# A change to a kernel

A Trainium2 kernel in Tile. Each change is traced through the code before it is run; then its result is given, and at the end why.

## The inputs

From the reference program:

~~~python
D_MODEL = 2048
BATCH = 1
SEQ = 256
DEPTH = 1
CHUNK = 64
D_BRANCH = D_MODEL // 2
HEAD_DIM = 64
RWKV_HEADS = D_BRANCH // HEAD_DIM
ATTN_HEADS = D_BRANCH // HEAD_DIM
LORA_DECAY = 64
LORA_ICLR = 64
DECAY_SCALE = 0.606531
PAST_CHUNKS = 8
PAST = PAST_CHUNKS * CHUNK
BAND = (PAST_CHUNKS + 1) * CHUNK
REL_CLIP = 256
N_BRANCH = 2
NORM_EPS = 1e-6
GN_EPS = 64e-5
IN_SIZES = (D_BRANCH,) * 8 + (D_MODEL,) * 2
D_IN = sum(IN_SIZES)
kernel_name = "hybrid_rwkv7_chunkattn_gated_block"
_first_inputs = setup_inputs
_narrow_inputs = setup_inputs
~~~

The reference program's inputs, by name, type and shape:

~~~text
x: float32 [1, 256, 2048]
pre_norm_g: float32 [1, 2048]
post_norm_g: float32 [1, 2048]
w_in: float32 [1, 2048, 12288]
mu_rkv: float32 [1, 3, 1024]
mu_wa: float32 [1, 2, 2048]
w0: float32 [1, 1024]
w1: float32 [1, 2048, 64]
w2: float32 [1, 64, 1024]
a0: float32 [1, 1024]
a1: float32 [1, 2048, 64]
a2: float32 [1, 64, 1024]
k_k: float32 [1, 1024]
k_a: float32 [1, 1024]
r_k: float32 [1, 16, 64]
ln_x_g: float32 [1, 1024]
ln_x_b: float32 [1, 1024]
rel_bias: float32 [1, 16, 513]
w_branch_rwkv: float32 [1, 1024, 2048]
w_branch_attn: float32 [1, 1024, 2048]
b_merge: float32 [1, 2, 2048]
w_out: float32 [1, 2048, 2048]
~~~

## The kernel

This version passes the check below. Parts that the changes do not touch are left out, as marked.

~~~python
from collections import deque
from contextlib import ExitStack
import concourse.bass as bass
import concourse.tile as tile
from concourse import mybir
from concourse.masks import make_identity
from concourse._compat import with_exitstack
F32 = mybir.dt.float32
F32R = mybir.dt.float32r
AF = mybir.ActivationFunctionType
ALU = mybir.AluOpType
AX = mybir.AxisListType
PSUM = bass.MemoryType.PSUM
DRAM = bass.MemoryType.DRAM
QF = 2
QB = 2
BQ = 2
BD = 1
NR = 3
NH = 4
NL = 4
ZI = 6
NWARM = 11
FIRST = ((0, 1), (1, 1), (2, 2))
ORDER = "q0 r2 v0 z0 v1 r6 r0 z2 q2 q4 q6 z4 r4 z6"
P = 128
D = 2048
DB = 1024
T = 256
C = 64
KT = D // P
KB = DB // P
DECAY = 0.606531
NORM_EPS = 1e-6
GN_EPS = 64e-5
V_PRE, V_MUW, V_MUA = 0, 16, 32
V_MUR, V_MUK, V_MUV = 48, 56, 64
V_A0, V_KK, V_KA, V_RK, V_LG, V_LB = 72, 80, 88, 96, 104, 112
NV = 120
H_A0, H_KA = 0, 8
O_R, O_K, O_V, O_ZR, O_Q, O_KA, O_VA, O_ZA, O_MR, O_MA = (
    0, 1024, 2048, 3072, 4096, 5120, 6144, 7168, 8192, 10240)
@with_exitstack
def kernel_body(ctx: ExitStack, tc, x, xt, vecs, w_in, wa1, w2, a2, w0, rel, w_br, w_ba, w_out, post_g, bm, out):
    nc = tc.nc
    PE, ACT, DVE, POOL = nc.tensor, nc.scalar, nc.vector, nc.gpsimd
    cp = ctx.enter_context(tc.tile_pool(name="cp", bufs=1))
    st = ctx.enter_context(tc.tile_pool(name="st", bufs=3))
    bg = ctx.enter_context(tc.tile_pool(name="bg", bufs=1))
    tp = ctx.enter_context(tc.tile_pool(name="tp", bufs=2))
    pm = ctx.enter_context(tc.tile_pool(name="pm", bufs=2, space=PSUM))
    ps = ctx.enter_context(tc.tile_pool(name="ps", bufs=4, space=PSUM))
    dr = ctx.enter_context(tc.tile_pool(name="dr", bufs=2, space=DRAM))
    def small(name):
        return ps.tile([P, 512], F32, tag="sm", name=name)
    def col(t, o):
        return t[:, o:o + 1]
    ahead = {}
    def queue(ins, go=True):
        e = ins.ins.engine
        if go and e in ahead:
            tc.add_manual_dep(ins.ins, ahead[e].name, mybir.DependencyInfo(
                mybir.DependencyClass.NoSync, mybir.DependencyReason.DATA), reason="queue")
        if go:
            ahead[e] = ins.ins
    def split(h, l, src, go=False):
        queue(ACT.activation(h, src, AF.Copy), go)
        queue(DVE.tensor_tensor(l, src, h.bitcast(F32), op=ALU.subtract), go)
    def w_tile(nm):
        return st.tile([P, 4, 256], F32, tag="raw", name=f"raw_{nm}", bufs=NR)
    def w_load(src, k0, c0, nm):
        t = w_tile(nm)
        nc.sync.dma_start(t, src[k0 * P:(k0 + 4) * P, c0:c0 + 256].rearrange("(k p) c -> p k c", p=P))
        return t
    def wide_chunks(src, c0, nm):
        def load(g):
            t = w_tile(f"{nm}{g}")
            nc.sync.dma_start(t.rearrange("p k c -> p (k c)").rearrange("p (k c) -> p k c", k=2),
                              src[g * 256:(g + 1) * 256, c0:c0 + 512].rearrange("(k p) c -> p k c", p=P))
            return t
        return [lambda g=g: load(g) for g in range(src.shape[0] // 256)]
    def chunks(src, ktiles, c0, nm):
        return [lambda g=g: w_load(src, g * 4, c0, f"{nm}{g}") for g in range(ktiles // 4)]
    vt = cp.tile([P, NV], F32, name="vt")
    nc.scalar.dma_start(vt, vecs)
    raw8 = bg.tile([P, 8, 4, 256], F32, tag="hth", name="raw8")
    hn = []
    hr = [bg.tile([P, n, 2, T], F32R, tag=t, name=f"hr_{t}") for t, n in (("A", 8), ("yrl", 4), ("yrh", 4))]
    xT = [bg.tile([P, 8, T], F32, tag=t, name=f"xT_{t}") for t in ("UV", "R")]
    xs2 = bg.tile([P, 4, T], F32, tag="bon", name="xs2")
    warm = cp.tile([P, 2], F32, name="warm")
    DVE.memset(warm, 1.0)
    ACT.activation(warm[:, 0:1], warm[:, 1:2], AF.Sqrt)
    wo = tp.tile([P, P], F32, tag="kk", name="wo")
# ... lines 95 to 98 left out
    def h_raw(k):
        t = hr[0][:, k] if k < 8 else hr[1 + (k - 8) // 4][:, k % 4]
        return t[:, 0, :], t[:, 1, :]
    def h_norm(k):
        return hn[0][:, k]
    def first_raw(g):
        def f(wh, wl):
            xg = xT[g // 2][:, (g % 2) * 4:(g % 2) * 4 + 4, :]
            raw = raw8[:, 2 * g]
            for k, n in FIRST if g == 0 else ((0, 4),):
                rows = slice((4 * g + k) * P, (4 * g + k + n) * P)
                queue(nc.sync.dma_start(xg[:, k:k + n, :], xt[rows, :].rearrange("(k p) t -> p k t", p=P)))
                queue((nc.sync if g else nc.scalar).dma_start(raw[:, k:k + n, :], w_in[rows, O_K:O_K + 256].rearrange("(k p) c -> p k c", p=P)))
            for k, n in FIRST if g == 0 else ((0, 4),):
                for i in range(k, k + n):
                    kk = 4 * g + i
                    hk = h_raw(kk)
                    queue(ACT.activation(hk[0], xg[:, i, :], AF.Copy, scale=col(vt, V_PRE + kk)), not g)
                    queue(DVE.scalar_tensor_tensor(hk[1], xg[:, i, :], col(vt, V_PRE + kk), hk[0].bitcast(F32),
                                                   op0=ALU.mult, op1=ALU.subtract), not g)
                split(wh[:, k:k + n, :], wl[:, k:k + n, :], raw[:, k:k + n, :], not g)
        f.whole = True
        return f
    def second_raw(g):
        def f(wh, wl):
            raw = raw8[:, 2 * g + 1]
            queue(nc.sync.dma_start(raw, w_in[g * 512:(g + 1) * 512, O_R:O_R + 256].rearrange("(k p) c -> p k c", p=P)))
            split(wh, wl, raw, not g)
            xg = xT[g // 2][:, (g % 2) * 4:(g % 2) * 4 + 4, :]
            if g == 0:
                queue(ACT.activation(xs2, xg, AF.Square))
            else:
                sq = bg.tile([P, 4, T], F32, tag=("v", "s", "v")[g - 1], name=f"xsq{g}")
                ACT.activation(sq, xg, AF.Square)
                DVE.tensor_tensor(xs2, xs2, sq, op=ALU.add)
        f.whole = True
        return f
    ident = cp.tile([P, P], F32, name="ident")
    make_identity(nc, ident)
    rones = tp.tile([P, 2, T], F32, tag="zs", name="rones", bufs=1)
    ones = rones[:, 1, 0:P]
    POOL.memset(ones, 1.0)
    onesb = cp.tile([P, P], F32, name="onesb")
# ... lines 142 to 144 left out
    onesr = cp.tile([P, P], F32R, name="onesr")
    DVE.tensor_copy(onesr, onesb)
    cen = cp.tile([P, P], F32, name="cen")
    DVE.scalar_tensor_tensor(cen, onesb, -1.0 / 64.0, ident, op0=ALU.mult, op1=ALU.add)
    eps = cp.tile([P, 3], F32, name="eps")
# ... lines 150 to 152 left out
    cum = cp.tile([P, 2, 65], F32, name="cum")
# ... lines 154 to 160 left out
    msk = cp.tile([P, 2, C], F32, name="msk")
    mtmp = tp.tile([P, 2, C], F32, tag="ta", name="mtmp")
# ... lines 163 to 166 left out
    m16 = cp.tile([P, C], F32, name="m16")
    POOL.memset(m16, 0.0)
    mt2 = tp.tile([P, C], F32, tag="ta", name="mt2")
# ... lines 170 to 175 left out
            POOL.affine_select(v, v, pattern=[[0, 16]], compare_op=ALU.is_ge, fill=0.0, base=o + b + 31, channel_multiplier=-1)
    DVE.tensor_copy(m16[64:128], mt2[64:128])
    om = cp.tile([P, 24], F32, name="om")
    DVE.tensor_scalar(om, vt[:, V_MUR:V_MUR + 24], -1.0, 1.0, op0=ALU.mult, op1=ALU.add)
    hv = cp.tile([P, 16], F32, name="hv")
    for o, v in ((H_A0, V_A0), (H_KA, V_KA)):
        DVE.tensor_scalar_mul(hv[:, o:o + 8], vt[:, v:v + 8], 0.5)
    side, back = deque(), deque()
    def step(d, n):
        while n > 0 and d:
            try:
                next(d[0])
                n -= 1
            except StopIteration:
                d.popleft()
    def pump(n):
        nonlocal turn
        turn += 1
        step(side, n)
        if turn % BD == 0:
            step(back, BQ)
    def drain():
        step(side, 10 ** 9)
        step(back, 10 ** 9)
    turn = 0
    plan = []
    def product(nm, raws, act, token_major, done=None, quota=1, before=None, wide=False, first=False):
        plan.append(dict(nm=nm, raws=raws, act=act, tm=token_major, done=done, quota=quota, before=before, wide=wide, first=first))
    def project(nm, c0, done, token_major=False, quota=1, **kw):
        product(nm, chunks(w_in, KT, c0, nm), kw.pop("act", h_norm), token_major, done, quota, **kw)
    def matmuls(acc, q, m, kk, k, wh, wl, first, last):
        a = q["act"](kk)
        ms = slice(m * P, (m + 1) * P)
        o = acc[:, m, 0:256]
        pair = not isinstance(a, tuple)
        if q["wide"]:
            wh, wl = (t.rearrange("p k c -> p (k c)").rearrange("p (k c) -> p k c", k=2) for t in (wh, wl))
# ... lines 213 to 218 left out
        else:
            ops = ((o, wh[:, k, ms], a[0]), (o, wh[:, k, ms], a[1]), (o, wl[:, k, ms], a[0]))
        for n, (d, u, v) in enumerate(ops):
            PE.matmul(d, u, v, start=first and n == 0, stop=last and n == len(ops) - 1)
    def run_plan():
        steps = [(q, g) for g in range(4) for q in plan[:2]] + [(q, g) for q in plan[2:] for g in range(len(q["raws"]))]
        parts = {}
        def prepare(n):
            q, g = steps[n]
            if q is plan[-1] and g == len(q["raws"]) - 1:
                wh = bg.tile([P, 4, 256], F32R, tag="v", name="wh_last")
                wl = bg.tile([P, 4, 256], F32R, tag="bon", name="wl_last")
            else:
                wh, wl = (st.tile([P, 4, 256], F32R, tag=t, name=f"{t}_{q['nm']}{g}", bufs=n) for t, n in (("wh", NH), ("wl", NL)))
# ... lines 233 to 235 left out
            else:
                split(wh, wl, raw())
            parts[n] = (wh, wl)
        ready = 0
        for n, (q, g) in enumerate(steps):
            while ready < len(steps) and ready <= n + 2:
                prepare(ready)
                ready += 1
            if g == 0:
                if q["before"]:
                    q["before"]()
                if q["first"]:
                    q["acc"] = small(f"acc_{q['nm']}").rearrange("p (m t) -> p m t", m=2)
                else:
                    q["acc"] = pm.tile([P, 2, 512], F32, tag="mm", name=f"acc_{q['nm']}")
            acc = q["acc"]
            ng = len(q["raws"])
            if q is plan[-1]:
                if g == ng - 1:
                    for m in range(2):
                        o = acc if not m else small("acc_last").unsqueeze(1).to_broadcast([P, 2, 512])
                        for kk in range(4 * ng):
                            matmuls(o, q, m, kk, kk % 4, *parts[n - ng + 1 + kk // 4], kk == 0, kk == 4 * ng - 1)
                        q["done"](o, m)
            elif q["wide"]:
                for m in range(2):
                    for k in range(2):
                        kk = 2 * g + k
                        matmuls(acc, q, m, kk, k, *parts[n], kk == 0, kk == 2 * ng - 1)
            else:
                if isinstance(q["act"](0), tuple) or q["tm"]:
                    cuts = [range(k, k + i) for k, i in FIRST] if n == 0 else (range(4),)
                else:
                    cuts = ()
                    wh, wl = parts[n]
                    for low in range(2):
                        for m in range(2):
                            for k in range(4):
                                a = q["act"](4 * g + k)
                                ms = slice(m * P, (m + 1) * P)
                                if low:
                                    PE.matmul(acc[:, m, 0:256], wl[:, k, ms], a[:, 0, :], start=False, stop=g == ng - 1 and k == 3)
                                else:
                                    PE.matmul(acc[:, m, :], wh[:, k, ms], a.rearrange("p n t -> p (n t)"), start=g == 0 and k == 0, stop=False)
                for ks in cuts:
                    for m in range(2):
                        for k in ks:
                            kk = 4 * g + k
                            one = q["first"]
                            matmuls(acc, q, m, kk, k, *parts[n], kk == 0 and (m == 0 or not one), kk == 4 * ng - 1 and (m == 1 or not one))
            if q is not plan[-1]:
                pump(q["quota"])
                if g == ng - 1 and q["done"]:
                    q["done"](acc)
    rbc = rones[:, 0, :]
    rb2 = rbc.unsqueeze(1).to_broadcast([P, 2, T])
    def norm_factor():
        DVE.tensor_tensor(xs2[:, 0:2, :], xs2[:, 0:2, :], xs2[:, 2:4, :], op=ALU.add)
        DVE.tensor_tensor(xs2[:, 0, :], xs2[:, 0, :], xs2[:, 1, :], op=ALU.add)
        pb = small("rb")
        PE.matmul(pb[:, :T], ones, xs2[:, 0, :], start=True, stop=True)
        ACT.activation(rbc, pb[:, :T], AF.Sqrt, scale=1.0 / D, bias=eps[:, 0:1])
        DVE.reciprocal(rbc, rbc)
    def normalise():
        hn.append(bg.tile([P, KT, 2, T], F32R, tag="hth", name="hn"))
        for g in range(4):
            xg = xT[g // 2][:, (g % 2) * 4:(g % 2) * 4 + 4, :]
            hg = hn[0][:, 4 * g:4 * g + 4]
            for i in range(4):
                DVE.scalar_tensor_tensor(xg[:, i, :], xg[:, i, :], col(vt, V_PRE + 4 * g + i), rbc, op0=ALU.mult, op1=ALU.mult)
            split(hg[:, :, 0, :], hg[:, :, 1, :], xg)
            yield
        RA.append(bg.tile([P, 2 * DB], F32, tag="R", name="RA"))
        nc.sync.dma_start(RA[0][64:128, DB:2 * DB], a2)
        POOL.memset(RA[0][0:64, DB:2 * DB], 0.0)
    def take(out, acc, raw=False):
        if raw:
            DVE.tensor_tensor(out, acc[:, :, 0:256], rb2, op=ALU.mult)
        else:
            ACT.activation(out, acc[:, :, 256:512], AF.Copy)
            DVE.tensor_tensor(out, acc[:, :, 0:256], out, op=ALU.add)
    w2e = bg.tile([65, DB], F32, tag="w2", name="w2e")
    RA = []
    zw = cp.tile([65, T], F32, name="zw")
    za = cp.tile([P, T], F32, name="za")
# ... lines 321 to 323 left out
    def lora_weights(q):
        if not q:
            ab = bg.tile([P, 8, 256], F32, tag="AB1", name="lab0")
            lab.extend((ab[:, 0:4], ab[:, 4:8]))
        else:
            lab.extend(bg.tile([P, 4, 256], F32, tag=t, name=f"lab_{t}") for t in ("Y", "s"))
        for g in (2 * q, 2 * q + 1):
            queue(nc.sync.dma_start(lab[g][:, :, 0:128], wa1[g * 512:(g + 1) * 512, :].rearrange("(k p) c -> p k c", p=P)))
    def lora_raw(g):
        def f(wh, wl):
            ab = lab[g]
            for n, o in ((0, V_MUW), (1, V_MUA)):
                mu = vt[:, o + 4 * g:o + 4 * g + 4].unsqueeze(2).to_broadcast([P, 4, 64])
                DVE.tensor_tensor(ab[:, :, 128 + 64 * n:192 + 64 * n], ab[:, :, 64 * n:64 * n + 64], mu, op=ALU.mult)
            split(wh, wl, ab)
        f.whole = True
        return f
    def lora_done(acc):
        sh = tp.tile([P, 2, T + 1], F32, tag="xs", name="lsh", bufs=2)
        POOL.memset(sh[:, :, 0:1], 0.0)
        take(sh[:, :, 1:T + 1], acc, True)
        t = tp.tile([P, T], F32, tag="ta", name="lz")
        DVE.tensor_tensor(t, sh[:, 0, 1:T + 1], sh[:, 1, 1:T + 1], op=ALU.subtract)
        DVE.tensor_tensor(t[0:64], t[0:64], sh[0:64, 1, 0:T], op=ALU.add)
        DVE.tensor_tensor(za[64:128], t[64:128], sh[64:128, 1, 0:T], op=ALU.add)
        ACT.activation(zw[0:64, :], t[0:64], AF.Tanh)
    yrt = []
    def yr(j):
        return yrt[0][:, j] if j < 4 else yrt[j // 2 - 1][:, j % 2]
    G = [None, None]
    HS = (slice(0, 64), slice(64, 128))
    SB = cp.tile([P, 4, 2, C], F32, name="SB")
    POOL.memset(SB, 0.0)
    def group_new(g):
        d = {}
        d["AB"] = [bg.tile([P, 2, 4, 4, C], F32, tag=(("AB0", "AB1"), ("yrl", "yrh"))[g][q], name=f"AB{g}{q}") for q in range(2)]
        d["v"] = bg.tile([P, 4, T], F32, tag="v", name=f"v{g}")
        d["bon"] = bg.tile([P, 4, T], F32, tag="bon", name=f"bon{g}")
        d["f"] = bg.tile([P, 4, 4], F32, tag="f", name=f"f{g}", bufs=2)
        d["s"] = bg.tile([P, 2, 512], F32, tag="s", name=f"s{g}")
        d["k"], d["r"] = {}, {}
        return d
    def group_decay(g):
        d = G[g]
        for i in range(2):
            p = small(f"lw{g}{i}")
            PE.matmul(p, zw[0:65, i * P:(i + 1) * P], w2e[0:65, g * 512:(g + 1) * 512], start=True, stop=True)
            ACT.activation(d["s"][:, i, :], p, AF.Tanh, scale=0.5)
            DVE.tensor_scalar(d["s"][:, i, :], d["s"][:, i, :], 0.5, 0.5, op0=ALU.mult, op1=ALU.add)
            yield
    def head_sums(sq, nm):
        hi, lo = (tp.tile([P, 2, T], F32R, tag="ta", name=f"{nm}{n}") for n in "hl")
        split(hi, lo, sq)
        p = small(nm)
        for n, t in enumerate((hi, lo)):
            PE.matmul(p, onesr, t.rearrange("p m t -> p (m t)"), start=n == 0, stop=n == 1)
        return p
    def duo_front(j0):
        g = j0 // 4
        d = G[g]
        q0 = j0 % 4
        qs = slice(q0, q0 + 2)
        k, r = d["k"][q0], d["r"][q0]
        if "A" not in d:
            d["A"] = bg.tile([P, 2, 4, 4, 2, C], F32, tag="A", name=f"A{g}")
            d["UV"] = bg.tile([P, 2, 4, 4, C], F32, tag="UV", name=f"UV{g}")
            for h in range(2):
                POOL.memset(d["UV"][HS[h], h], 0.0)
        AB, A, v, UV = d["AB"][q0 // 2], d["A"], d["v"], d["UV"]
        def ab(n, hs=slice(0, P)):
            return AB[hs, :, :, n, :].rearrange("p j c t -> p (j c) t")
        def ch(t, hs=slice(0, P)):
            return t[hs].rearrange("p j (c t) -> p (j c) t", c=4)
        sq = tp.tile([P, 2, T], F32, tag="kk", name=f"sq{j0}")
        for m in range(2):
            ACT.activation(sq[:, m, :], k[:, m, :], AF.Square, scale=col(vt, V_KK + j0 + m))
        pn = head_sums(sq, f"pn{j0}")
        rn = tp.tile([P, 2, T], F32, tag="rn", name=f"rn{j0}", bufs=1)
        ACT.activation(rn.rearrange("p m t -> p (m t)"), pn, AF.Sqrt)
        yield
        pp = tp.tile([P, 8, 65], F32, tag="pp", name=f"pp{j0}")
        iv = tp.tile([P, 8, C], F32, tag="iv", name=f"iv{j0}", bufs=1)
        ta = tp.tile([P, 2, T], F32, tag="ta", name=f"ta{j0}")
        for m in range(2):
            pc = small(f"pc{j0}{m}")
            for i in range(2):
                PE.matmul(pc[:, i * 130:(i + 1) * 130], d["s"][:, i, (q0 + m) * P:(q0 + m + 1) * P],
                          cum.rearrange("p c t -> p (c t)"), start=True, stop=True)
            pcv = pc[:, 0:260].rearrange("p (c t) -> p c t", c=4)
            ACT.activation(pp[:, 4 * m:4 * m + 4, :], pcv, AF.Exp, scale=-DECAY)
            ACT.activation(iv[:, 4 * m:4 * m + 4, :], pcv[:, :, 1:65], AF.Exp, scale=DECAY)
            pa = small(f"pa{j0}{m}")
            PE.matmul(pa[:, :T], RA[0][:, DB + (j0 + m) * P:DB + (j0 + m + 1) * P], za, start=True, stop=True)
            ACT.activation(ta[:, m, :], pa[:, :T], AF.Tanh, scale=0.5, bias=col(hv, H_A0 + j0 + m))
            yield
# ... lines 419 to 422 left out
        fr = tp.tile([P, 8], F32, tag="fr", name=f"fr{j0}")
        DVE.reciprocal(fr, pp[:, :, 0])
        frv = fr.rearrange("p (m c) -> p m c", m=2)
        ppv = pp.rearrange("p (m c) t -> p m c t", m=2)
        DVE.tensor_tensor(d["f"][:, qs, 0:3], frv[:, :, 1:4], ppv[:, :, 0:3, 64], op=ALU.mult)
        DVE.tensor_tensor(ab(1), ch(r), pp[:, :, 1:65], op=ALU.mult)
        yield
        kk = tp.tile([P, 2, T], F32, tag="kk", name=f"kk{j0}")
        for m in range(2):
            DVE.scalar_tensor_tensor(kk[:, m, :], k[:, m, :], col(vt, V_KK + j0 + m), rn[:, m, :], op0=ALU.mult, op1=ALU.mult)
        DVE.scalar_tensor_tensor(ab(0), ch(kk), -1.0, pp[:, :, 0:64], op0=ALU.mult, op1=ALU.mult)
        yield
        DVE.scalar_tensor_tensor(kk, ta, 1.0, kk, op0=ALU.add, op1=ALU.mult)
        for h in range(2):
            DVE.scalar_tensor_tensor(ab(2 + h, HS[h]), ch(kk, HS[h]), 0.5, iv[HS[h]], op0=ALU.mult, op1=ALU.mult)
        yield
        for m in range(2):
            DVE.tensor_scalar(ta[:, m, :], ta[:, m, :], 1.0, col(hv, H_KA + j0 + m), op0=ALU.subtract, op1=ALU.mult)
        DVE.scalar_tensor_tensor(k, ta, 1.0, k, op0=ALU.add, op1=ALU.mult)
        for h in range(2):
            DVE.tensor_tensor(ab(3 - h, HS[h]), ch(k, HS[h]), iv[HS[h]], op=ALU.mult)
        yield
        for m in range(2):
            DVE.scalar_tensor_tensor(r[:, m, :], r[:, m, :], col(vt, V_RK + j0 + m), k[:, m, :], op0=ALU.mult, op1=ALU.mult)
        pb = head_sums(r, f"pb{j0}")
        DVE.tensor_tensor(d["bon"][:, qs, :], pb.rearrange("p (m t) -> p m t", m=2), v[:, qs, :], op=ALU.mult)
        yield
        for m in range(2):
            jj = q0 + m
            pv = small(f"pv{j0}{m}")
            for c in range(4):
                for h in range(2):
                    PE.matmul(pv[HS[1 - h], c * C:(c + 1) * C], v[:, jj, c * C:(c + 1) * C], cen[:, HS[h]], start=True, stop=True)
            ACT.activation(UV[64:128, 0, jj].rearrange("p c v -> p (c v)"), pv[64:128, 0:256], AF.Copy)
            ACT.activation(UV[0:64, 1, jj].rearrange("p c v -> p (c v)"), pv[0:64, 0:256], AF.Copy)
            yield
            pA = [small(f"pA{j0}{m}{h}") for h in range(2)]
            for c in range(4):
                for h in range(2):
# ... lines 462 to 471 left out
    def group_back(g):
        d = G[g]
        AB, A, UV = d["AB"], d["A"], d["UV"]
        Au = A.rearrange("p h j c a t -> p h (j c) a t")
        nb = dr.tile([2, 4, 16, 16, 16], F32, tag="nb", name=f"nb{g}")
        rb = dr.tile([2, 4, 16, 16, 16], F32, tag="rb", name=f"rb{g}")
# ... lines 478 to 481 left out
        N = tp.tile([P, 16, 16], F32, tag="Z2", name=f"N{g}", bufs=3)
        nc.scalar.dma_start(N.rearrange("p i j -> p (i j)"), nb.rearrange("h b u i j -> (h b u) (i j)"))
        S = tp.tile([P, 16, 16], F32, tag="Z2", name=f"S{g}", bufs=3)
        pr = tp.tile([P, 256], F32, tag="kk", name=f"pr{g}")
        POOL.memset(S, 0.0)
        POOL.memset(S.rearrange("p i j -> p (i j)")[:, 0:256:17], 1.0)
        R = RA[0][:, 0:DB].rearrange("p (u t) -> p u t", u=16)
# ... lines 489 to 497 left out
                yield
        nc.scalar.dma_start(rb.rearrange("h b u i j -> (h b u) (i j)"), S.rearrange("p i j -> p (i j)"))
        for h in range(2):
            for b in range(4):
                p0 = 64 * h + 16 * b
                nc.scalar.dma_start(R[p0:p0 + 16, :, 16 * b:16 * b + 16], rb[h, b].rearrange("u i j -> i u j"))
        yield
        Rq = [R[:, q * 8:q * 8 + 8, :] for q in range(2)]
        A2, B2 = [slice(64 * h, 64 * h + 32) for h in range(2)], [slice(64 * h + 32, 64 * h + 64) for h in range(2)]
        p1, p2, p3, p4, Zt, Z2 = ([None, None] for _ in range(6))
        for q in range(2):
            Tj = tp.tile([P, 8, C], F32, tag="pp", name=f"T{g}{q}")
            DVE.transpose(Tj.rearrange("p u t -> p (u t)"), Rq[q].rearrange("p u t -> p (u t)"))
            p1[q] = small(f"z{g}{q}")
            for u in range(8):
                for h in range(2):
                    PE.matmul(p1[q][HS[h], u * C:(u + 1) * C], Au[HS[h], h, q * 8 + u, 0, :], Tj[HS[h], u, :], start=True, stop=True)
        yield
        for q in range(2):
            Zt[q] = tp.tile([P, 8, C], F32, tag="W", name=f"Z{g}{q}", bufs=2)
            DVE.tensor_tensor(Zt[q], p1[q].rearrange("p (u t) -> p u t", u=8), m16.unsqueeze(1).to_broadcast([P, 8, C]), op=ALU.mult)
            p2[q] = small(f"xx{g}{q}")
            for u in range(8):
                for h in range(2):
                    PE.matmul(p2[q][HS[h], u * C:(u + 1) * C], Zt[q][HS[h], u, :], Rq[q][HS[h], u, :], start=True, stop=True)
        yield
        for q in range(2):
            DVE.tensor_tensor(Rq[q], p2[q].rearrange("p (u t) -> p u t", u=8), Rq[q], op=ALU.add)
            T2 = tp.tile([P, 8, 32], F32, tag="Z2", name=f"T2{g}{q}", bufs=3)
            DVE.transpose(T2, Rq[q][:, :, 0:32])
            p3[q] = small(f"z2{g}{q}")
            for u in range(8):
                for h in range(2):
                    PE.matmul(p3[q][B2[h], u * 32:(u + 1) * 32], Au[A2[h], h, q * 8 + u, 0, 32:64], T2[A2[h], u, :], start=True, stop=True)
        yield
        for q in range(2):
            Z2 = tp.tile([P, 8, 32], F32, tag="Z2", name=f"Z2{g}{q}", bufs=3)
            ACT.activation(Z2[32:64].rearrange("p u t -> p (u t)"), p3[q][32:64, 0:256], AF.Copy)
            DVE.tensor_copy(Z2[96:128].rearrange("p u t -> p (u t)"), p3[q][96:128, 0:256])
            p4[q] = small(f"x2{g}{q}")
            for u in range(8):
                for h in range(2):
                    PE.matmul(p4[q][A2[h], u * 32:(u + 1) * 32], Z2[B2[h], u, :], Rq[q][B2[h], u, 32:64], start=True, stop=True)
        yield
        for q in range(2):
            ACT.activation(Rq[q][0:32, :, 32:64], p4[q][0:32, 0:256].rearrange("p (u t) -> p u t", u=8), AF.Copy)
            DVE.tensor_copy(Rq[q][64:96, :, 32:64], p4[q][64:96, 0:256].rearrange("p (u t) -> p u t", u=8))
        yield
        BTs = []
        for c in range(3):
            BTs.append(tp.tile([P, 4, P], F32, tag="BT", name=f"BT{g}{c}", bufs=3))
            pt = small(f"pt{g}{c}")
            for jj in range(4):
                PE.transpose(pt[:, jj * P:(jj + 1) * P], AB[jj // 2][:, jj % 2, c, 2:4, :].rearrange("p a t -> p (a t)"), ident)
            ACT.activation(BTs[c].rearrange("p j t -> p (j t)"), pt, AF.Copy)
        yield
        Y = bg.tile([P, 4, 4, C], F32, tag=("Y", "v")[g], name=f"Y{g}")
        d["Y"] = Y
        for c in range(4):
            pw = small(f"pw{g}{c}")
            for jj in range(4):
                for h in range(2):
                    PE.matmul(pw[HS[h], jj * C:(jj + 1) * C], A[:, h, jj, c, 0, :], UV[:, h, jj, c, :], start=jj == 0, stop=jj == 3 and not c)
            for jj in range(4):
                for h in range(2):
                    if c:
                        PE.matmul(pw[HS[h], jj * C:(jj + 1) * C], AB[jj // 2][:, jj % 2, c, 0, :], SB[:, jj, h, :], start=False, stop=jj == 3)
            W = tp.tile([P, 4, C], F32, tag="W", name=f"W{g}{c}", bufs=2)
            ACT.activation(W.rearrange("p j t -> p (j t)"), pw[:, 0:256], AF.Copy)
            pu = small(f"pu{g}{c}")
            for jj in range(4):
                for h in range(2):
                    PE.matmul(pu[HS[h], jj * C:(jj + 1) * C], R[HS[h], jj * 4 + c, :], W[HS[h], jj, :], start=True, stop=True)
            puv = pu[:, 0:256].rearrange("p (j t) -> p j t", j=4)
            DVE.tensor_copy(UV[HS[0], 0, :, c], puv[HS[0]])
            ACT.activation(UV[HS[1], 1, :, c], puv[HS[1]], AF.Copy)
            yield
            py = small(f"py{g}{c}")
            for jj in range(4):
                for h in range(2):
                    if c:
                        PE.matmul(py[HS[h], jj * C:(jj + 1) * C], SB[:, jj, h, :], AB[jj // 2][:, jj % 2, c, 1, :], start=jj == 0, stop=False)
            if c < 3:
                pg = small(f"pg{g}{c}")
                for jj in range(4):
                    for h in range(2):
                        PE.matmul(pg[HS[h], jj * C:(jj + 1) * C], BTs[c][:, jj, HS[h]], UV[:, h, jj, c, :], start=True, stop=True)
            for jj in range(4):
                for h in range(2):
                    PE.matmul(py[HS[h], jj * C:(jj + 1) * C], UV[:, h, jj, c, :], A[:, h, jj, c, 1, :], start=jj == 0 and not c, stop=jj == 3)
            if c < 3:
                pgv = pg[:, 0:256].rearrange("p (j t) -> p j t", j=4)
                for h in range(2):
                    fb = d["f"][HS[h], :, c].unsqueeze(2).to_broadcast([C, 4, C])
                    src = pgv[HS[h]]
                    sh = SB[HS[h], :, h, :]
                    if c:
                        DVE.tensor_tensor(sh, src, sh, op=ALU.add)
                        src = sh
                    DVE.tensor_tensor(sh, src, fb, op=ALU.mult)
            ACT.activation(Y[:, :, c, :], py[:, 0:256].rearrange("p (j t) -> p j t", j=4), AF.Copy)
            yield
        Yf = Y.rearrange("p j c t -> p j (c t)")
        for q in range(2):
            sq = tp.tile([P, 2, T], F32, tag="kk", name=f"ysq{g}{q}")
            ACT.activation(sq, Yf[:, 2 * q:2 * q + 2, :], AF.Square, scale=0.125)
            pvr = small(f"pvr{g}{q}")
            for m in range(2):
                PE.matmul(pvr[:, m * T:(m + 1) * T], onesb, sq[:, m, :], start=True, stop=True)
            rs = tp.tile([P, 2, T], F32, tag="pp", name=f"rs{g}{q}")
            ACT.activation(rs.rearrange("p m t -> p (m t)"), pvr, AF.Sqrt, bias=eps[:, 1:2])
            d[f"rs{q}"] = rs
        yield
        for q in range(2):
            for m in range(2):
                jj = 2 * q + m
                j = 4 * g + jj
                rs = d[f"rs{q}"][:, m, :]
                DVE.reciprocal(rs, rs)
                DVE.scalar_tensor_tensor(Yf[:, jj, :], Yf[:, jj, :], col(vt, V_LG + j), rs, op0=ALU.mult, op1=ALU.mult)
                yield
                DVE.scalar_tensor_tensor(Yf[:, jj, :], Yf[:, jj, :], col(vt, V_LB + j), d["bon"][:, jj, :], op0=ALU.add, op1=ALU.add)
                yield
        d["ready"] = True
    def rkv(j0, what):
# ... lines 623 to 625 left out
        def done(acc):
            nmk = "rkv"[what]
            xs = tp.tile([P, 2, T + 1], F32, tag="xs", name=f"xs{nmk}{j0}", bufs=2)
            POOL.memset(xs[:, :, 0:1], 0.0)
            take(xs[:, :, 1:T + 1], acc, j0 == 0 or (j0, what) == (2, 1))
            if what == 2:
                dst = d["v"][:, q0:q0 + 2, :]
            else:
                dst = tp.tile([P, 2, T], F32, tag=nmk, name=f"{nmk}{j0}")
                d[nmk][q0] = dst
            for m in range(2):
                j = j0 + m
                ACT.activation(dst[:, m, :], xs[:, m, 1:T + 1], AF.Copy, scale=col(om, 8 * what + j))
                DVE.scalar_tensor_tensor(dst[:, m, :], xs[:, m, 0:T], col(vt, V_MUR + 8 * what + j), dst[:, m, :], op0=ALU.mult, op1=ALU.add)
            if what == 2:
                side.append(duo_front(j0))
        return done
    kept = []
    def r0_done(acc):
        norm_factor()
        side.append(normalise())
        G[0] = group_new(0)
        nc.sync.dma_start(w2e[0:64, :], w2)
        nc.sync.dma_start(w2e[64:65, :], w0)
        rkv(0, 1)(kept[0])
        rkv(0, 0)(acc)
    product("k0", [first_raw(q) for q in range(4)], h_raw, False, kept.append, first=True)
    product("r0", [second_raw(q) for q in range(4)], h_raw, False, r0_done, first=True)
    def v0_raw(g):
        def f():
            t = w_tile(f"v0{g}")
            queue(nc.sync.dma_start(t, w_in[g * 512:(g + 1) * 512, O_V:O_V + 256].rearrange("(k p) c -> p k c", p=P)))
            if g in (1, 2):
                lora_weights(g - 1)
            return t
        return f
    product("v0", [v0_raw(g) for g in range(4)], h_raw, False, lambda acc: rkv(0, 2)(acc), quota=0)
    def lora_end(acc):
        lora_done(acc)
        side.insert(0, group_decay(0))
    product("lora", [lora_raw(q) for q in range(4)], h_raw, False, lora_end)
    def project_rkv(j0):
        def fresh():
            if j0 == 4:
                G[1] = group_new(1)
                side.append(group_decay(1))
        project(f"k{j0}", O_K + j0 * P, lambda acc: rkv(j0, 1)(acc), quota=QF, before=fresh, act=h_raw if j0 == 2 else h_norm)
        project(f"r{j0}", O_R + j0 * P, lambda acc: rkv(j0, 0)(acc), quota=QF)
        project(f"v{j0}", O_V + j0 * P, lambda acc: rkv(j0, 2)(acc), quota=QF)
    def z_gate(acc, nm, z):
        take(z, acc)
        th = tp.tile([P, 2, T], F32, tag="ta", name=f"th{nm}")
        ACT.activation(th, z, AF.Tanh, scale=0.5)
        DVE.scalar_tensor_tensor(z, th, 1.0, z, op0=ALU.add, op1=ALU.mult)
        return z
    def gate(j0, z):
        y = G[j0 // 4]["Y"].rearrange("p j c t -> p j (c t)")[:, j0 % 4:j0 % 4 + 2, :]
        DVE.scalar_tensor_tensor(z, y, 0.5, z, op0=ALU.mult, op1=ALU.mult)
        hl = yrt[0][:, j0:j0 + 2] if j0 < 4 else yrt[j0 // 2 - 1]
        split(hl[:, :, 0, :], hl[:, :, 1, :], z)
        yield
    def project_zr(j0):
        def done(acc):
            if not yrt:
                yrt.extend(bg.tile([P, n, 2, T], F32R, tag=t, name=f"yr_{t}") for t, n in (("AB1", 4), ("w2", 2), ("s", 2)))
            z = tp.tile([P, 2, T], F32, tag="iv" if j0 == ZI else "xs", name=f"zr{j0}", bufs=1 if j0 == ZI else 2)
            z_gate(acc, f"r{j0}", z)
            if "ready" in G[j0 // 4]:
                step([gate(j0, z)], 1)
            else:
                back.append(gate(j0, z))
        project(f"zr{j0}", O_ZR + j0 * P, done, quota=QB)
    va = []
    def project_va(n):
        def done(acc):
            ACT.activation(va[0][:, n * 512:(n + 1) * 512], acc[:, 0, :], AF.Copy)
            DVE.tensor_copy(va[1][:, n * 512:(n + 1) * 512], acc[:, 1, :])
        def first_va():
            t = bg.tile([P, 2, DB], F32, tag="AB0", name="va")
            va.extend((t[:, 0, :], t[:, 1, :]))
        product(f"va{n}", wide_chunks(w_in, O_VA + n * 512, f"va{n}"), h_norm, True, done, quota=QB, before=None if n else first_va, wide=True)
    ya = []
    def attend(j0, q, k, z):
        E = bg.tile([P, 4, T], F32, tag=("Y", "bon")[j0 // 2 % 2], name=f"E{j0}")
        nc.scalar.dma_start(E, bass.AP(rel.tensor, 2 * j0 * 513 + 129, [[1, P], [513, 4], [1, T]]))
        POOL.memset(E[0:64, :, 0:64], -1e30)
        yield
        spans = (slice(0, 128), slice(128, 384))
        mxs = []
        for m in range(2):
# ... lines 716 to 721 left out
            S = att[0][:, 2 * m:2 * m + 2, :]
            mx = tp.tile([P, 4, 3], F32, tag="mx", name=f"mx{j}")
            mxs.append(mx)
            for h in range(2):
                DVE.scalar_tensor_tensor(S[:, h, 0:128], pS[h][:, 0:128], 0.125, E[:, 2 * m + h, 0:128][:, ::-1], op0=ALU.mult, op1=ALU.add)
                DVE.scalar_tensor_tensor(S[:, h, 128:384], pS[h][:, 128:384], 0.125, E[:, 2 * m + h, :][:, ::-1], op0=ALU.mult, op1=ALU.add)
            for n, cs in enumerate(spans):
                DVE.tensor_reduce(mx[:, 2 * n:2 * n + 2, 0], S[:, :, cs], axis=AX.X, op=ALU.max, negate=True)
            yield
        for m in range(2):
            S, mx = att[0][:, 2 * m:2 * m + 2, :], mxs[m]
            for n, cs in enumerate(spans):
                for h in range(2):
                    ACT.activation(S[:, h, cs], S[:, h, cs], AF.Exp, bias=mx[:, 2 * n + h, 0:1], accum_out=mx[:, 2 * n + h, 1:2])
            DVE.reciprocal(mx[:, :, 2], mx[:, :, 1])
            for n, cs in enumerate(spans):
                for h in range(2):
                    DVE.tensor_scalar_mul(S[:, h, cs], S[:, h, cs], mx[:, 2 * n + h, 2:3])
            yield
        for m in range(2):
            S = att[0][:, 2 * m:2 * m + 2, :]
# ... lines 743 to 749 left out
        for m in range(2):
            for n, c0, c1 in ((0, 0, 256), (1, 256, 384)):
                for h in range(2):
                    vc = slice((2 * (j0 + m) + h) * C, (2 * (j0 + m) + h + 1) * C)
                    PE.matmul(po[m][HS[h], 128 * n:256], va[n][:, vc], att[1][:, 2 * m + h, c0:c1], start=not n, stop=bool(n))
        yield
        for m in range(2):
            j = j0 + m
            yg = tp.tile([P, T], F32, tag="rn", name=f"ya{j}", bufs=1)
# ... lines 759 to 761 left out
    tiles = {j0: {} for j0 in range(0, 8, 2)}
    def place(n):
        while not att:
            step(back, 1)
        return late[0][:, n]
    late = []
    def got(j0, **kw):
        t = tiles[j0]
        t.update(kw)
        if len(t) == 3:
            a = attend(j0, t["q"], t["k"], t["z"])
            (back if ya else later).append(a)
    def project_qk(j0):
        def done(what, tag):
            def f(acc):
                if j0 < 4:
                    t = tp.tile([P, 2, T], F32, tag=tag, name=f"a{what}{j0}")
                else:
                    t = place(j0 - 4 + (what == "k"))
                take(t, acc)
                got(j0, **{what: t})
            return f
        project(f"q{j0}", O_Q + j0 * P, done("q", "k"), quota=QB)
        project(f"ak{j0}", O_KA + j0 * P, done("k", "r"), quota=QB)
    def project_za(j0):
        def done(acc):
            if j0 < 4:
                z = tp.tile([P, 2, T], F32, tag="BT" if j0 else "zs", name=f"za{j0}", bufs=3 if j0 else 1)
            else:
                z = place(2 + j0 // 2)
            got(j0, z=z_gate(acc, f"a{j0}", z))
        project(f"za{j0}", O_ZA + j0 * P, done, quota=QB)
    later = []
    att = []
    def start_att():
        late.append(bg.tile([P, 6, 2, T], F32, tag="A", name="late"))
        att.extend(bg.tile([P, 4, 384], F32, tag=t, name=f"att_{t}") for t in ("yrl", "yrh"))
        ya.extend(bg.tile([P, 4, 2, T], F32R, tag=t, name=f"ya_{t}") for t in ("UV", "R"))
        back.extend(later)
        later.clear()
        yield
# ... lines 803 to 808 left out
    def start_merge():
        drain()
        mg.append(bg.tile([P, KT, T], F32R, tag="A", name="mgh"))
        mg.extend(bg.tile([P, KB, T], F32R, tag=t, name=f"mgl_{t}") for t in ("AB0", "yrl"))
    def turn_merged(c, t):
        for i in range(2):
            pm_t = small(f"tm{c}{i}")
            for u in range(2):
                for m in range(2):
                    PE.transpose(pm_t[:, u * T + m * P:u * T + (m + 1) * P], t[:, m, (2 * i + u) * P:(2 * i + u + 1) * P], ident)
            j = 4 * c + 2 * i
            split(mg[0][:, j:j + 2, :], mg[1 + j // 8][:, j % 8:j % 8 + 2, :], pm_t.rearrange("p (u t) -> p u t", u=2))
            yield
    for c in range(4):
        ts = {}
        def load_bias(w, c=c, ts=ts):
            def f():
                if not (c or w):
                    start_merge()
                bb = tp.tile([P, 512], F32, tag="bb", name=f"bb{w}{c}")
                ts["b"] = bb
                tc.keep_in_program_order(nc.sync.dma_start(bb, bm[w * D + c * 512:w * D + (c + 1) * 512].partition_broadcast(P)))
                if not w:
                    if c % 2:
                        ts[0], ts[1] = (bg.tile([P, 2, 512], F32, tag=t, name=f"g{c}_{t}") for t in ("Y", "bon"))
                    else:
                        g = bg.tile([P, 2, 2, 512], F32, tag="yrh", name=f"g{c}")
                        ts[0], ts[1] = g[:, 0], g[:, 1]
            return f
        def dm(w, c=c, ts=ts):
            def f(acc):
                t = ts[w]
                DVE.tensor_tensor(t, acc, ts["b"].unsqueeze(1).to_broadcast([P, 2, 512]), op=ALU.add)
                ACT.activation(t, t, AF.Tanh, scale=0.5)
            return f
        def du(w, c=c, ts=ts):
            def f(acc):
                DVE.scalar_tensor_tensor(ts[w], ts[w], 1.0, acc, op0=ALU.add, op1=ALU.mult)
                if w:
                    DVE.tensor_tensor(ts[0], ts[0], ts[1], op=ALU.add)
                    back.append(turn_merged(c, ts[0]))
            return f
        def wide(nm, src, k0, act, done, before=None):
            product(nm, wide_chunks(src, k0, nm), act, True, done, before=before, wide=True)
        wide(f"mr{c}", w_in, O_MR + c * 512, h_norm, dm(0), load_bias(0))
        wide(f"ma{c}", w_in, O_MA + c * 512, h_norm, dm(1), load_bias(1))
# ... lines 855 to 857 left out
    def start_out():
        fin["x"] = [bg.tile([P, D], F32, tag=t, name=f"xr_{t}") for t in ("yrh", "AB1")]
        fin["og"] = bg.tile([P, 2, D], F32, tag="hth", name="og")
        fin["gb"] = bg.tile([P, D], F32, tag="UV", name="gb")
        fin["so"] = cp.tile([P, 2, 5], F32, name="so")
        fin["sv"] = cp.tile([P, 2, 3], F32, name="sv")
        nc.scalar.dma_start(fin["gb"], post_g.partition_broadcast(P))
        for i in range(2):
            nc.scalar.dma_start(fin["x"][i], x[i * P:(i + 1) * P, :])
    def out_part(acc, cs, n, i):
        jk = tp.tile([P, 512], F32, tag="kk", name=f"jk{n}{i}")
        ACT.activation(jk[:, 0:cs.stop - cs.start], acc, AF.Square, accum_out=fin["so"][:, i, n:n + 1])
        DVE.tensor_tensor(fin["og"][:, i, cs], acc, fin["gb"][:, cs], op=ALU.mult)
    def out_last(acc, i):
        sv, og, xr, cs = fin["sv"][:, i, :], fin["og"], fin["x"][i], slice(1792, 2048)
        jk = tp.tile([P, 512], F32, tag="kk", name=f"jk4{i}")
# ... lines 874 to 877 left out
        cuts = [(0, 256), (256, 768), (768, 1280), (1280, 1792), (1792, 2048)]
        for n, (c0, c1) in enumerate(cuts):
            cs = slice(c0, c1)
            if n == 2 and i == 1:
                ACT.activation(og[:, i, cs], og[:, i, cs], AF.Copy, scale=sv[:, 2:3])
                POOL.tensor_tensor(xr[:, cs], og[:, i, cs], xr[:, cs], op=ALU.add)
            else:
                DVE.scalar_tensor_tensor(xr[:, cs], og[:, i, cs], sv[:, 2:3], xr[:, cs], op0=ALU.mult, op1=ALU.add)
        if i == 1:
            cuts[2:4] = cuts[3], cuts[2]
        for n, (c0, c1) in enumerate(cuts):
            (nc.sync, nc.scalar)[n % 2].dma_start(out[i * P:(i + 1) * P, c0:c1], xr[:, c0:c1])
    def wide_done(n):
        def f(acc):
            for i in range(2):
                out_part(acc[:, i, :], slice(n * 512, (n + 1) * 512), n, i)
        return f
    def out_done(acc):
        for i in range(2):
            out_part(acc[:, i, 0:256], slice(1536, 1792), 3, i)
            sv = fin["sv"][:, i, 0:1]
            DVE.tensor_reduce(sv, fin["so"][:, i, 0:4], axis=AX.X, op=ALU.add)
            DVE.tensor_scalar(sv, sv, 1.0 / D, eps[:, 2:3], op0=ALU.mult, op1=ALU.add)
    def mg_act(k):
        return mg[0][:, k, :], mg[1 + k // 8][:, k % 8, :]
    for n in range(3):
        product(f"o{n}", wide_chunks(w_out, n * 512, f"o{n}"), mg_act, True, wide_done(n), before=None if n else start_out, wide=True)
# ... lines 905 to 907 left out
def kernel(**inputs):
# ... lines 909 to 912 left out
    def cols(v):
        return v.reshape(-1, P).T
    mu = a["mu_rkv"][0]
    vecs = np.ascontiguousarray(np.concatenate([
# ... lines 917 to 928 left out
    for n, v in arrays.items():
        ins[n + "_d"] = v
        args.append(nc.dram_tensor(n + "_d", v.shape, F32, kind="ExternalInput").ap())
    out = nc.dram_tensor("out_d", (T, D), F32, kind="ExternalOutput").ap()
    with tile.TileContext(nc, schedule_with_timeline_sim=True) as tc:
        kernel_body(tc, *args, out)
    r = run_bass_kernel_spmd(nc, [ins], core_ids=[0])
    return r.results[0]["out_d"].reshape(1, T, D)
~~~

## The check

Each version is built for the chip and then run in the instruction-level simulator with its race detector on. The run must end, and the outputs must be finite and agree with the reference within bounds. A version can fail by a data race, a semaphore race, a deadlock, NaN or inf, wrong values, a read of memory that it has not written, or a refusal by the build. The simulator fills memory that was never written with NaN and refuses most reads of bytes that still belong to an earlier tile. Tile gives a tile its slot at its first write; tiles of one tag take their slots in the order in which the code first writes them, while other ready work may be reordered; a deadlock over slots is found when the kernel is built.

## Change 1, to the kernel above

~~~diff
--- before.py
+++ after.py
@@ -184,8 +184,7 @@
     def step(d, n):
         while n > 0 and d:
             try:
-                next(d[0])
-                n -= 1
+                n -= next(d[0]) or 1
             except StopIteration:
                 d.popleft()
     def pump(n):
@@ -365,17 +364,21 @@
         return d
     def group_decay(g):
         d = G[g]
+        if not g:
+            yield QF
         for i in range(2):
             p = small(f"lw{g}{i}")
             PE.matmul(p, zw[0:65, i * P:(i + 1) * P], w2e[0:65, g * 512:(g + 1) * 512], start=True, stop=True)
             ACT.activation(d["s"][:, i, :], p, AF.Tanh, scale=0.5)
             DVE.tensor_scalar(d["s"][:, i, :], d["s"][:, i, :], 0.5, 0.5, op0=ALU.mult, op1=ALU.add)
             yield
-    def head_sums(sq, nm):
+    def head_parts(sq, nm):
         hi, lo = (tp.tile([P, 2, T], F32R, tag="ta", name=f"{nm}{n}") for n in "hl")
         split(hi, lo, sq)
+        return hi, lo
+    def head_sums(parts, nm):
         p = small(nm)
-        for n, t in enumerate((hi, lo)):
+        for n, t in enumerate(parts):
             PE.matmul(p, onesr, t.rearrange("p m t -> p (m t)"), start=n == 0, stop=n == 1)
         return p
     def duo_front(j0):
@@ -397,7 +400,9 @@
         sq = tp.tile([P, 2, T], F32, tag="kk", name=f"sq{j0}")
         for m in range(2):
             ACT.activation(sq[:, m, :], k[:, m, :], AF.Square, scale=col(vt, V_KK + j0 + m))
-        pn = head_sums(sq, f"pn{j0}")
+        parts = head_parts(sq, f"pn{j0}")
+        yield
+        pn = head_sums(parts, f"pn{j0}")
         rn = tp.tile([P, 2, T], F32, tag="rn", name=f"rn{j0}", bufs=1)
         ACT.activation(rn.rearrange("p m t -> p (m t)"), pn, AF.Sqrt)
         yield
@@ -444,7 +449,9 @@
         yield
         for m in range(2):
             DVE.scalar_tensor_tensor(r[:, m, :], r[:, m, :], col(vt, V_RK + j0 + m), k[:, m, :], op0=ALU.mult, op1=ALU.mult)
-        pb = head_sums(r, f"pb{j0}")
+        parts = head_parts(r, f"pb{j0}")
+        yield
+        pb = head_sums(parts, f"pb{j0}")
         DVE.tensor_tensor(d["bon"][:, qs, :], pb.rearrange("p (m t) -> p m t", m=2), v[:, qs, :], op=ALU.mult)
         yield
         for m in range(2):
@@ -506,13 +513,13 @@
         A2, B2 = [slice(64 * h, 64 * h + 32) for h in range(2)], [slice(64 * h + 32, 64 * h + 64) for h in range(2)]
         p1, p2, p3, p4, Zt, Z2 = ([None, None] for _ in range(6))
         for q in range(2):
-            Tj = tp.tile([P, 8, C], F32, tag="pp", name=f"T{g}{q}")
+            Tj = tp.tile([P, 8, C], F32, tag="xs", name=f"T{g}{q}", bufs=2)
             DVE.transpose(Tj.rearrange("p u t -> p (u t)"), Rq[q].rearrange("p u t -> p (u t)"))
             p1[q] = small(f"z{g}{q}")
             for u in range(8):
                 for h in range(2):
                     PE.matmul(p1[q][HS[h], u * C:(u + 1) * C], Au[HS[h], h, q * 8 + u, 0, :], Tj[HS[h], u, :], start=True, stop=True)
-        yield
+        yield BQ
         for q in range(2):
             Zt[q] = tp.tile([P, 8, C], F32, tag="W", name=f"Z{g}{q}", bufs=2)
             DVE.tensor_tensor(Zt[q], p1[q].rearrange("p (u t) -> p u t", u=8), m16.unsqueeze(1).to_broadcast([P, 8, C]), op=ALU.mult)
@@ -520,7 +527,7 @@
             for u in range(8):
                 for h in range(2):
                     PE.matmul(p2[q][HS[h], u * C:(u + 1) * C], Zt[q][HS[h], u, :], Rq[q][HS[h], u, :], start=True, stop=True)
-        yield
+        yield BQ
         for q in range(2):
             DVE.tensor_tensor(Rq[q], p2[q].rearrange("p (u t) -> p u t", u=8), Rq[q], op=ALU.add)
             T2 = tp.tile([P, 8, 32], F32, tag="Z2", name=f"T2{g}{q}", bufs=3)
@@ -529,7 +536,7 @@
             for u in range(8):
                 for h in range(2):
                     PE.matmul(p3[q][B2[h], u * 32:(u + 1) * 32], Au[A2[h], h, q * 8 + u, 0, 32:64], T2[A2[h], u, :], start=True, stop=True)
-        yield
+        yield BQ
         for q in range(2):
             Z2 = tp.tile([P, 8, 32], F32, tag="Z2", name=f"Z2{g}{q}", bufs=3)
             ACT.activation(Z2[32:64].rearrange("p u t -> p (u t)"), p3[q][32:64, 0:256], AF.Copy)
@@ -538,11 +545,11 @@
             for u in range(8):
                 for h in range(2):
                     PE.matmul(p4[q][A2[h], u * 32:(u + 1) * 32], Z2[B2[h], u, :], Rq[q][B2[h], u, 32:64], start=True, stop=True)
-        yield
+        yield BQ
         for q in range(2):
             ACT.activation(Rq[q][0:32, :, 32:64], p4[q][0:32, 0:256].rearrange("p (u t) -> p u t", u=8), AF.Copy)
             DVE.tensor_copy(Rq[q][64:96, :, 32:64], p4[q][64:96, 0:256].rearrange("p (u t) -> p u t", u=8))
-        yield
+        yield BQ
         BTs = []
         for c in range(3):
             BTs.append(tp.tile([P, 4, P], F32, tag="BT", name=f"BT{g}{c}", bufs=3))
@@ -550,7 +557,7 @@
             for jj in range(4):
                 PE.transpose(pt[:, jj * P:(jj + 1) * P], AB[jj // 2][:, jj % 2, c, 2:4, :].rearrange("p a t -> p (a t)"), ident)
             ACT.activation(BTs[c].rearrange("p j t -> p (j t)"), pt, AF.Copy)
-        yield
+        yield BQ
         Y = bg.tile([P, 4, 4, C], F32, tag=("Y", "v")[g], name=f"Y{g}")
         d["Y"] = Y
         for c in range(4):
@@ -564,6 +571,7 @@
                         PE.matmul(pw[HS[h], jj * C:(jj + 1) * C], AB[jj // 2][:, jj % 2, c, 0, :], SB[:, jj, h, :], start=False, stop=jj == 3)
             W = tp.tile([P, 4, C], F32, tag="W", name=f"W{g}{c}", bufs=2)
             ACT.activation(W.rearrange("p j t -> p (j t)"), pw[:, 0:256], AF.Copy)
+            yield BQ
             pu = small(f"pu{g}{c}")
             for jj in range(4):
                 for h in range(2):
@@ -571,7 +579,7 @@
             puv = pu[:, 0:256].rearrange("p (j t) -> p j t", j=4)
             DVE.tensor_copy(UV[HS[0], 0, :, c], puv[HS[0]])
             ACT.activation(UV[HS[1], 1, :, c], puv[HS[1]], AF.Copy)
-            yield
+            yield BQ
             py = small(f"py{g}{c}")
             for jj in range(4):
                 for h in range(2):
@@ -596,7 +604,7 @@
                         src = sh
                     DVE.tensor_tensor(sh, src, fb, op=ALU.mult)
             ACT.activation(Y[:, :, c, :], py[:, 0:256].rearrange("p (j t) -> p j t", j=4), AF.Copy)
-            yield
+            yield BQ
         Yf = Y.rearrange("p j c t -> p j (c t)")
         for q in range(2):
             sq = tp.tile([P, 2, T], F32, tag="kk", name=f"ysq{g}{q}")
@@ -604,7 +612,7 @@
             pvr = small(f"pvr{g}{q}")
             for m in range(2):
                 PE.matmul(pvr[:, m * T:(m + 1) * T], onesb, sq[:, m, :], start=True, stop=True)
-            rs = tp.tile([P, 2, T], F32, tag="pp", name=f"rs{g}{q}")
+            rs = tp.tile([P, 2, T], F32, tag="xs", name=f"rs{g}{q}", bufs=2)
             ACT.activation(rs.rearrange("p m t -> p (m t)"), pvr, AF.Sqrt, bias=eps[:, 1:2])
             d[f"rs{q}"] = rs
         yield
@@ -701,7 +709,7 @@
             ACT.activation(va[0][:, n * 512:(n + 1) * 512], acc[:, 0, :], AF.Copy)
             DVE.tensor_copy(va[1][:, n * 512:(n + 1) * 512], acc[:, 1, :])
         def first_va():
-            t = bg.tile([P, 2, DB], F32, tag="AB0", name="va")
+            t = bg.tile([P, 2, DB], F32, tag="va", name="va")
             va.extend((t[:, 0, :], t[:, 1, :]))
         product(f"va{n}", wide_chunks(w_in, O_VA + n * 512, f"va{n}"), h_norm, True, done, quota=QB, before=None if n else first_va, wide=True)
     ya = []
@@ -825,7 +833,7 @@
             def f():
                 if not (c or w):
                     start_merge()
-                bb = tp.tile([P, 512], F32, tag="bb", name=f"bb{w}{c}")
+                bb = tp.tile([P, 512], F32, tag="xs", name=f"bb{w}{c}", bufs=2)
                 ts["b"] = bb
                 tc.keep_in_program_order(nc.sync.dma_start(bb, bm[w * D + c * 512:w * D + (c + 1) * 512].partition_broadcast(P)))
                 if not w:
~~~

### Trace

1. The diff, in order.
- `step`: the cost of a step becomes `next(d[0]) or 1`.
- `group_decay`: an idle `yield QF` first when g=0.
- `head_sums` is split into `head_parts` (two `ta` tiles) and `head_sums`, with a yield between them, at both uses in `duo_front`.
- `group_back`: `Tj` and `rs` move from tag `pp` to `xs` (bufs 2). Many yields now cost BQ=2, and there is one new yield between `W` and `pu`.
- `va` moves from tag `AB0` to its own tag `va`.
- `bb` moves from its own tag to `xs`.

2. `step`: can a yielded number break the count? A bare yield gives None, so the cost is 1. BQ and QF are 2. `while n > 0` also ends at -1. `step([gate(j0, z)], 1)` uses a list, but `gate` yields once, so n becomes 0 and `popleft` is never called. `place` calls `step(back, 1)`, which still advances one step per call. `drain` passes 10**9, so costs of 2 do not cut it short. Closed.

3. `group_decay(0)` is inserted ahead of a `normalise()` that has done its four g trips (lora pumps four times at quota 1). At k2, pump 1 takes the idle yield (n 2 to 0) and pump 2 makes both halves of `d["s"]`. Pump 3 ends the generator, finishes `normalise` (RA) and starts `duo_front(0)`. `lora_done` wrote `zw` and `za` before the insert. `d["s"]` and RA are still written before `pc` and `pa` read them.

4. `head_parts`: who can take `ta` between the split and the matmuls? `hi` and `lo` fill both slots. In `duo_front`, `ta{j0}` is created after `pn` in the first use; in the second its last reader, `DVE.scalar_tensor_tensor(k, ta, ...)`, comes before `head_parts(r, ...)`. A foreign taker is `th` of `z_gate`. It would wait for the matmul on `hi`, which needs only `onesr`, `hi` and a `sm` bank, and nothing of `th`. `take(z, acc)` has already read `acc` before `th` is written, so the projection's bank is not held either. No cycle. The same values reach `onesr`, because nothing rewrites `hi` or `lo`.

5. `xs` shapes: its largest tile is [P,2,257] F32 = 2056 bytes. `Tj` is 8*64*4 = 2048, `rs` is 2*256*4 = 2048 and `bb` is 2048. All fit. `Tj` is written whole by the transpose and `rs` whole by the Sqrt, so no NaN bytes are read. Engines are unchanged.

6. `xs` slots: can they lock? There are two. The long holder is `zr{j0}`, live from `z_gate` to `gate`. `ORDER` gives r2, r6, r0, r4; zr6 uses `iv` (ZI=6). The fatal case would be zr2 and zr0 both holding slots before group 0's `Tj` or `rs` is written, since each gate needs `Y`.
 The timing is counted in pumps, where some yields are left out. One duo has three products of four pumps, at two side steps each. `duo_front` shows about 15 steps, so `group_back(0)` starts near the end of the j0=4 products, some 15 pumps before the `ORDER` part. Its visible costs are about 6 pumps to the BTs, 12 for the c loop and 5 for the tail. The hidden inverse loop may add about 8. It ends near pump 17 of the `ORDER` part.
 q0 takes 8 pumps, so zr2 is done at 12; v0 takes 8, z0 4, v1 8, r6 4, r0 4, so zr0 is done at 40. By then `ready` is set and its gate runs at once. Only zr2 can be held during `group_back(0)`.

7. With zr2 holding one slot, do `Tj` and `rs` fit in the other? `Tj` for q=0 is released by its `p1` matmuls, then q=1 takes the slot. `rs` for q=0 is read after both `rs` tiles are written in code order, so `rs` for q=1 waits for `DVE.reciprocal(rs, rs)` and the multiplies of jj=0,1. Those need `rs0`, `Yf[:, 0:2]` and `vt`, not `rs1`. The Square for q=1 reads other columns and stands before. The wait therefore ends; it is not a cycle.

8. Group 1: `back` is a FIFO, so gate(2) may stand behind `group_back(1)`. Its instructions need only `Y0`, z and `yrt`; nothing there waits for group 1's `xs` tiles. zr0's z goes at once, zr6 is in `iv`, and zr4 comes after q4, whose `place` runs `back` until `att` exists. One free slot again remains for `Tj` and `rs`.

9. Slower back steps and `BT`: za2 takes a `BT` slot (bufs 3) at about pump 44. Group 1's BTs are written near pump 32. Were za2 first, BT2 would wait for the c=0 reader `pg`, which does not need BT2; its `pt` would hold one of four `sm` banks and leave three for `pw`, `pu`, `py`, `pg`, used in turn. No lock. The new yield between `W` and `pu` holds one `W` of two; only `group_back` uses that tag, and `pw` is already read.

10. `bb` in `xs`: `start_merge` drains first, so every gate has been traced. `bb0` and `bb1` of one c fill both slots and are freed by `dm(0)` and `dm(1)`. The next `bb` is the same rotation as with its own two slots. The DMA kept in program order waits only for consumers of earlier products, whose weight loads precede it.

11. `va`: first written by `done` of va0, all 512-column halves by va0 and va1, read by `attend` later. A private tag removes the wait on `AB00`; `mgl_AB0` still waits for AB00's readers.

12. Space: +8192 (`va`) - 4096 (`bb`) = +4096 bytes per partition. The visible sum:
- `cp` about 8256.
- `st` 12288+16384+16384 = 45056.
- `bg` before: 32768+16384+4*8192+2*8192+5*4096+128 = 118912.
- `tp` before: about 48448.
 That makes 220672 before and 224768 after. The Trainium skill gives 224 KiB active (229376) and about 208 KiB (212992) after the descriptor scratch. The passing code already sums above 212992, so in this build that scratch cannot be fully reserved; every DMA shown is on sync or scalar. Against 229376 some 4608 bytes remain. Tags in left-out lines could take part of that, so this item closes only as likely.

13. Weighing: arithmetic is unchanged, and each moved tile is fully written before it is read. The riskiest new access is `rs` for q=1 in `xs` beside a held zr2; it is closed by the independent `DVE.reciprocal(rs, rs)` of q=0. The largest remaining doubt is SBUF space, then a slot deadlock if hidden yields are far more numerous than counted. The forecast is that the version passes.

Verdict before the run: it passes the check (chance of passing: 80 in 100).

### Result

The version deadlocked.

~~~text
DeadlockException: Deadlock detected!
Tile UV1_1799 (needed by I-1800, InstMemset from kernel.py::394) is waiting for a slot of tag 'UV' of pool 'bg' (bufs=1); all of that tag's slots are held by UV0_886.
Tile bon1_1238 (needed by I-2099, InstTensorTensor from kernel.py::455) is waiting for a slot of tag 'bon' of pool 'bg' (bufs=1); all of that tag's slots are held by bon0_476.
Tile pg00_2157 (needed by I-2158, InstMatmult from kernel.py::592) is waiting for a slot of tag 'sm' of pool 'ps' (bufs=4); all of that tag's slots are held by pA400_2144, pA401_2145, pb4_2096, pv40_2133.
Tile A1_1798 (needed by I-2154, InstTensorTensor from kernel.py::472) is waiting for a slot of tag 'A' of pool 'bg' (bufs=1); all of that tag's slots are held by A0_885.
Tile acc_zr0_3930 (needed by I-3931, InstMatmult from kernel.py::278) is waiting for a slot of tag 'mm' of pool 'pm' (bufs=2); all of that tag's slots are held by acc_zr2_2820, acc_zr6_3785.
Tile wh_za20_4008 (needed by I-4012, InstActivation from kernel.py::67) is waiting for a slot of tag 'wh' of pool 'st' (bufs=4); all of that tag's slots are held by wh_zr00_3833, wh_zr01_3871, wh_zr02_3924, wh_zr03_3966.
Tile raw_za23_4094 (needed by I-4095, InstDMACopy from kernel.py::73) is waiting for a slot of tag 'raw' of pool 'st' (bufs=3); all of that tag's slots are held by raw_za20_4010, raw_za21_4040, raw_za22_4071.
If the tiles on a line above must be live at the same time, raise bufs= for their tag or give some of them another tag.
  line 941, in kernel: with tile.TileContext(nc, schedule_with_timeline_sim=True) as tc:
~~~

## Trying a fix

The four `sm` slots that `pg00` needs are held by duo 4. `pb4` waits to write `bon1` (`bon0` held), `pv40` needs `UV1` (`UV0` held), and `pA400`, `pA401` need `A1` (`A0` held). `group_back(0)` still reads all three group 0 tiles, behind `pg00`: a cycle. The creation numbers 2096, 2133, 2144, 2145 and 2157 show that `duo_front(4)` was traced past that step. The many `yield BQ` lines set it off: each uses a pump's whole back quota, while `side` still takes two steps, and the two extra yields in `duo_front` do not offset that. A repair must trace `group_back(0)` to `ready` before duo 4 takes a bank that waits for it. A check before `head_parts(r, ...)` covers `bon`, `UV` and `A` together and keeps the new costs.

~~~diff
--- before.py
+++ after.py
@@ -450,4 +450,6 @@
         for m in range(2):
             DVE.scalar_tensor_tensor(r[:, m, :], r[:, m, :], col(vt, V_RK + j0 + m), k[:, m, :], op0=ALU.mult, op1=ALU.mult)
+        while g and "ready" not in G[0]:
+            step(back, 1)
         parts = head_parts(r, f"pb{j0}")
         yield
~~~

All `sm` tiles of group 0 now precede `pb4`; what duo 4 takes earlier, `pn`, `pc` and `pa`, drains without `bon1`, `UV1` or `A1`. The loop ends if, as is likely, a left-out line appends `group_back(0)` to `back` when `duo_front(2)` ends; `side` is first in, first out. Group 0 also becomes ready before zr2, so its `xs` slot is freed at once. Remaining risks are SBUF space and slower group 1 steps against `BT`; passing is more likely than not. Chance of passing: 75 in 100.

The patched version passed the check.

The run confirms that the cycle is gone, that the loop ends, and that slots and space suffice; the patched version was not run on a chip. It does not prove that `group_back(0)` is appended where the forecast guessed from left-out lines. That zr2 finds group 0 ready follows from the first message: `pb4_2096` was created before `acc_zr2_2820`, and the new loop stands before `pb4`. The patch cures the fault, but gives up the spacing of what is left of `group_back(0)`: `step(back, 1)` traces it in one burst, tail included. The forecast's "A repair must trace" is too strict: a repair that left group 0 enough banks to finish would also break the cycle.

## Why change 1 failed

Tiles of one tag take their slots in the order in which the code first writes them. A bank that waits on a buffer whose slots are all held must therefore stand after every bank that the buffer's present holder still needs, unless enough banks remain for that holder to finish. Before the change only pace kept this order for the `pv` and `pA` banks: bare yields gave `back` two steps a pump.

On a chip. The build stops while the instructions are being ordered, so no program exists and nothing reaches a chip.

The trace in hindsight. No step set `duo_front(4)` against `group_back(0)`. Step 6 followed only `xs`. Step 9 counted `sm` banks only for group 1's c loop, beside which it placed no front; the count was never made for group 0. Its word on the new yield looked only at `W` and `pw`. Step 13 then named `rs` in `xs` as the riskiest access. It tied a slot deadlock to hidden yields far more numerous than counted, but the counts of step 6 needed no such excess.

Step 6's own estimates held the warning. The back starts some 15 pumps before the `ORDER` part and the j0=6 products start 12 before. Two side steps a pump bring the front's thirteenth piece, the first `pv`, in about the seventh pump there, roughly ten pumps into `group_back(0)`. Step 6 put the c loop well after that: about 8 pumps hidden plus 6 to the BTs.

The exact pump cannot be recounted, since the inverse loop is not printed. But `bufs=4` for `ps`, the single `A`, `UV` and `bon` slots, and the writes out of `pb` and `pv` into `bon` and `UV` were printed. The write from `pA` into `A` stands in left-out lines; only the message points to it.

Step 12's space doubt did not come true: the patched version, with the same tiles, passed.

To carry over. When a change alters the pace of two interleaved generators that share a tag, recompute which one writes its tiles of that tag first. Then check whether those tiles can be released without a buffer whose slots the other generator still holds. If they cannot, enough slots of the shared tag must remain for the other generator to finish.
